# A change to a kernel

A Trainium2 kernel in Tile. Each change is traced through the code before it is run; then its result is given, and at the end why.

## The inputs

From the reference program:

~~~python
D_MODEL = 2048
BATCH = 1
SEQ = 512
DEPTH = 1
CTX_LEN = 256
GRID_W = 64
MIX_WIDTH = D_MODEL
POOL_WIDTH = 3 * MIX_WIDTH // 4
SSM_WIDTH = MIX_WIDTH - POOL_WIDTH
POOL_WINDOWS = (2, 4, 8, 16)
N_POOL_GROUPS = len(POOL_WINDOWS)
POOL_GROUP = POOL_WIDTH // N_POOL_GROUPS
SSM_GROUP = 16
N_SSM_GROUPS = SSM_WIDTH // SSM_GROUP
SSM_STATE = 64
D_FF = 5632
CONV_K = 3
DT_MIN, DT_MAX = 1e-3, 1e-1
EPS = 1e-6
kernel_name = "hybrid_pool_s5_prefix_dit_block"
_drawn_inputs = setup_inputs
def setup_inputs(seed: int = 0) -> dict:
    key = jax.random.key(seed)
    ks = jax.random.split(key, 26)
    f32 = jnp.float32
    nrm = lambda k, shape, s: jax.random.normal(k, shape, f32) * s
    G, P, H = N_SSM_GROUPS, SSM_STATE, SSM_GROUP
    a_im_base = jnp.pi * jnp.arange(P, dtype=f32)
    return {
        "x": nrm(ks[0], (BATCH, SEQ, D_MODEL), 1.0),
        "c": nrm(ks[1], (BATCH, D_MODEL), 1.0),
        "ctx": nrm(ks[2], (BATCH, CTX_LEN, D_MODEL), 1.0),
        "c_ctx": nrm(ks[3], (D_MODEL,), 1.0),
        "w_ada": nrm(ks[4], (DEPTH, D_MODEL, 6 * D_MODEL), 0.5 * D_MODEL ** -0.5),
        "b_ada": nrm(ks[5], (DEPTH, 6 * D_MODEL), 0.02),
        "w_in": nrm(ks[6], (DEPTH, D_MODEL, MIX_WIDTH), D_MODEL ** -0.5),
        "w_pool": nrm(ks[7], (DEPTH, N_POOL_GROUPS, POOL_GROUP, POOL_GROUP), POOL_GROUP ** -0.5),
        "pool_scale": 1.0 + nrm(ks[8], (DEPTH, POOL_WIDTH), 0.02),
        "ssm_a_re": -0.5 + nrm(ks[9], (DEPTH, 2, G, P), 0.01),
        "ssm_a_im": a_im_base + nrm(ks[10], (DEPTH, 2, G, P), 0.01),
        "ssm_log_dt": jax.random.uniform(ks[11], (DEPTH, 2, G), f32, math.log(DT_MIN), math.log(DT_MAX)),
        "ssm_b_re": nrm(ks[12], (DEPTH, 2, G, P, H), (2 * H) ** -0.5),
        "ssm_b_im": nrm(ks[13], (DEPTH, 2, G, P, H), (2 * H) ** -0.5),
        "ssm_c_re": nrm(ks[14], (DEPTH, 2, G, H, P), P ** -0.5),
        "ssm_c_im": nrm(ks[15], (DEPTH, 2, G, H, P), P ** -0.5),
        "ssm_d": nrm(ks[16], (DEPTH, SSM_WIDTH), 1.0),
        "w_glu": nrm(ks[17], (DEPTH, SSM_WIDTH, SSM_WIDTH), SSM_WIDTH ** -0.5),
        "w_out": nrm(ks[18], (DEPTH, MIX_WIDTH, D_MODEL), MIX_WIDTH ** -0.5),
        "g_pre_mix": 1.0 + nrm(ks[19], (DEPTH, D_MODEL), 0.02),
        "g_post_mix": 1.0 + nrm(ks[20], (DEPTH, D_MODEL), 0.02),
        "g_pre_ffn": 1.0 + nrm(ks[21], (DEPTH, D_MODEL), 0.02),
        "g_post_ffn": 1.0 + nrm(ks[22], (DEPTH, D_MODEL), 0.02),
        "w_up": nrm(ks[23], (DEPTH, D_MODEL, 2 * D_FF), D_MODEL ** -0.5),
        "w_conv": nrm(ks[24], (DEPTH, CONV_K, CONV_K, 2 * D_FF), 1.0 / CONV_K),
        "w_down": nrm(ks[25], (DEPTH, D_FF, D_MODEL), D_FF ** -0.5),
    }
def setup_inputs(seed=0):
    import zlib
    import numpy as np
    out = dict(_drawn_inputs(seed))
    spreads = {}
    factors = {'ctx': 64.0,
     'c_ctx': 64.0,
     'pool_scale': 8.0,
     'ssm_a_re': 64.0,
     'ssm_a_im': 43.272,
     'ssm_log_dt': 49.936,
     'ssm_b_re': 59.224,
     'ssm_b_im': 64.0,
     'ssm_c_re': 57.904,
     'ssm_c_im': 63.184,
     'g_pre_mix': 8.0,
     'g_post_mix': 8.0,
     'g_pre_ffn': 18.704,
     'g_post_ffn': 32.967}
    for name, (base, spread) in spreads.items():
        noise = np.random.default_rng([zlib.crc32(name.encode()), seed]).standard_normal(out[name].shape)
        drawn = base * np.exp(spread * noise) if base else spread * noise
        out[name] = __import__('jax').numpy.asarray(drawn.astype(out[name].dtype))
    for name, factor in factors.items():
        out[name] = (out[name] * factor).astype(out[name].dtype)
    return out
~~~

## The kernel

This version passes the check below. Parts that the changes do not touch are left out, as marked.

~~~python
import math
from contextlib import ExitStack
import numpy as np
import concourse.bass as bass
import concourse.tile as tile
from concourse import mybir
import concourse._compat as _compat
def _warn_once_fixed(msg, *args, **kwargs):
    pass
_compat.warn_once_per_call_stack = _warn_once_fixed
try:
    _compat.log.warn_once_per_call_stack = _warn_once_fixed
# ... lines 13 to 18 left out
AF = mybir.ActivationFunctionType
OP = mybir.AluOpType
D = 2048
KT = 16
NCTX = 256
NLAT = 512
G, P, H = 32, 64, 16
DFF = 5632
NP = DFF // 128
EPS = 1e-6
T = 8
NCH = 96
# ... lines 31 to 44 stand in the diff
            else:
# ... lines 46 to 68 stand in the diff
        assert k == key, (k, key)
        self.made[self.i] = None
        self.i += 1
        return hi, lo
class Threads:
    def __init__(self, share):
        self.th, self.page, self.share, self.debt = [], 0, share, 0.0
    def add(self, gen, prio=2):
        t = [gen, self.page, False, prio]
        self.th.append(t)
        self.th.sort(key=lambda u: u[3])
        return t
    def _step(self, t):
        try:
            c, lag = next(t[0])
            t[1] = self.page + lag
            return c
        except StopIteration:
            t[2] = True
            self.th.remove(t)
            return 0.0
    def tick(self, us=5.2):
        self.page += us / 5.2
        left = us * self.share - self.debt
        for t in list(self.th):
            while not t[2] and t[1] <= self.page and left > 0:
                left -= self._step(t)
        self.debt = max(0.0, -left)
    def drain(self):
        self.finish(*list(self.th))
    def finish(self, *ts):
        for t in ts:
            while not t[2]:
                self.page = max(self.page, t[1])
                self._step(t)
def emit(tc, A, out, xs_dram, dbg=None):
    nc = tc.nc
    V, S, PO, PE = nc.vector, nc.scalar, nc.gpsimd, nc.tensor
    es = ExitStack()
    es.enter_context(tc.manual_schedule())
    sb = es.enter_context(tc.tile_pool(name="sb", bufs=1))
    ps = es.enter_context(tc.tile_pool(name="ps", bufs=8, space=bass.MemoryType.PSUM))
    ring = es.enter_context(tc.tile_pool(name="ring", bufs=1))
# ... lines 112 to 114 left out
    def dump(name, ap):
        if dbg is not None and name in dbg:
            nc.sync.dma_start(dbg[name], ap)
    def shaped(t, shape, parts=slice(0, 128)):
        n = 1
        for x in shape:
            n *= x
        assert n <= 1024
        v = t[parts, :n]
        if len(shape) == 2:
            v = v.rearrange("p (a b) -> p a b", a=shape[0])
        elif len(shape) == 3:
            v = v.rearrange("p (a b c) -> p a b c", a=shape[0], b=shape[1])
        elif len(shape) == 4:
            v = v.rearrange("p (a b c d) -> p a b c d", a=shape[0], b=shape[1], c=shape[2])
        return v
    def pg(name, shape=(1024,), dt=F32, parts=128):
        return shaped(sb.tile([128, 1024], dt, name=name, tag="pg", bufs=NPG), shape, slice(0, parts))
    def bank(name, cols=512, parts=128):
        t = ps.tile([128, 512], F32, name=name, tag="bank")
# ... lines 135 to 142 stand in the diff
        PE.matmul(o, ahi, bhi, start=start, stop=False)
        PE.matmul(o, ahi, blo, start=False, stop=False)
        PE.matmul(o, alo, bhi, start=False, stop=stop)
    pages = [(("ws", i), A["w_ssm"][i]) for i in range(8)]
    GLU = 3
    GO = (3, 2, 1, 0)
    BO = [3 * g + k for g in GO for k in range(3)]
    pages += [(("wp", 2 * b + j), A["w_inp"][2 * b + j]) for b in BO for j in range(2)]
    for g in GO:
        pages.append((("wq", g, 0), A["w_pool"][g, :, 0:768]))
        pages.append((("wq", g, 1), A["w_pool"][g, :, 768:1152]))
    for d in range(4):
        for i in range(6):
            if (d, i) == (3, GLU):
                pages += [(("wg", k), A["w_glu"][k]) for k in range(2)]
            pages.append((("wo", d, i), A["w_out1"][d, 5 - i]))
    pages += [(("wo2", d, i), A["w_out2"][d, i]) for d in range(4) for i in range(2)]
    NH = 2
    for tp_ in range(2):
        pages += [(("uh", tp_, i, j), A["w_up"][i, j]) for i in range(NH) for j in range(4)]
    sched = []
    downs = [("D", g, d) for g in range(NGRP - 1) for d in range(4)]
    for i in range(NP):
        sched.append(("U", i))
        if GRP < i < NP - 2 and i != NP - GRP + 2:
            sched.append(downs.pop(0))
# ... lines 169 to 183 stand in the diff
    nc.scalar.dma_start(colp[:], A["cols"])
    bcol, gcol, ccol = colp[:, 0:6, :], colp[:, 6:10, :], colp[:, 10:12, :]
    ssp = pg("ssp", (3, 32))
    nc.scalar.dma_start(ssp, A["ssm_s"])
    srow = pa.tile([128, 2048], F32, name="srow")
    ident = cst("ident", [128, 128])
    nc.scalar.dma_start(ident[:], A["ident"])
    pscol = cst("pscol", [128, 12])
    rcnt = pa.tile([128, 4, 16], F32, name="rcnt")
    hmask = cst("hmask", [128, 16])
    sbr = pg("sbr", (2, 32, 16))
    BBt = pa.tile([128, 1040], F32, name="bb")
    V.memset(BBt[:, 1024:], 0.0)
    BB = BBt[:, :1024].rearrange("p (r g h) -> p r g h", r=2, g=32)
    PIOt = pa.tile([128, 1024], F32, name="pio")
# ... lines 199 to 201 left out
    lpt = pa.tile([128, 1024], F32, name="lp4")
# ... lines 203 to 209 left out
    S.activation(scol[:, :, 0], ccol[:, 0, :], AF.Copy)
    S.activation(scol[:, :, 1], ccol[:, 1, :], AF.Copy)
# ... lines 212 to 219 left out
    tb = p0.tile([128, 32, 16], F32, name="tb")
    PWp = pg("pw", (9, 2, 32))
    def Z(i):
        return sm[:, i, :]
    def ptt(o, a, b, op):
        PO.tensor_tensor(o, a, b, op=op)
    def pts(o, a, s1, op0, s2=None, op1=None):
        if s2 is None:
            PO.tensor_scalar(o, a, s1, None, op0=op0)
        else:
            PO.tensor_scalar(o, a, s1, s2, op0=op0, op1=op1)
# ... lines 231 to 237 left out
    def exp_acc(o, x, t1, t2, t3, t4):
# ... lines 239 to 249 left out
        for e in (t3, t3, t1):
            pts(t4, e, 127.0, OP.add, 8388608.0, OP.mult)
            PO.tensor_copy(smi[:], t4)
            ptt(o, o, smi[:].bitcast(F32), OP.mult)
    are, aim, ldt = ssp[:, 0, :], ssp[:, 1, :], ssp[:, 2, :]
# ... lines 255 to 271 left out
        S.activation(Z(6), Z(1), AF.Sin, scale=0.5)
# ... lines 273 to 346 left out
        V.tensor_tensor(t, r, r, op=OP.mult)
        V.tensor_tensor(t, t, v, op=OP.mult)
        V.tensor_scalar(t, t, -0.5, 1.5, op0=OP.mult, op1=OP.add)
        V.tensor_tensor(r, r, t, op=OP.mult)
# ... lines 351 to 421 left out
        V.tensor_tensor(hc[q][1], xc[q], hc[q][0].bitcast(F32), op=OP.subtract)
    ul, uc2 = [None] * 4, [None] * 2
    wcur = {}
    def u_piece(q, j, gb, ctx):
# ... lines 426 to 435 left out
        whi, wlo = wcur[0]
# ... lines 437 to 511 left out
    def gpair_load(nt):
        gpair[nt] = p0.tile([128, 2, 1024], F32, name="adag", tag="adak", bufs=3)
# ... lines 514 to 516 left out
        for hf in range(2):
            V.scalar_tensor_tensor(scr[:], g[:, hf], 1.0, srow[:, hf * 1024:(hf + 1) * 1024], op0=OP.mult,
                                   op1=OP.mult, accum_out=gacc[:, 2 * hf, 0, nt:nt + 1])
    NGP = 7
    at(31, cond_rows)
    for nt, r in enumerate((34, 35, 36, 37, 38, 39, 40)):
        at(r, lambda nt=nt: gpair_dot(nt))
    for nt, r in enumerate((32, 32, 33, 34, 35, 36, 37)):
        at(r, lambda nt=nt: gpair_load(nt))
# ... lines 526 to 529 left out
    W.dahead = 0
# ... lines 531 to 546 left out
    W.dahead = 1
# ... lines 548 to 550 left out
    p1 = ph1.enter_context(tc.tile_pool(name="p1", bufs=1))
# ... lines 552 to 554 left out
    upad = p1.tile([128, 528], F32, name="up")
# ... lines 556 to 568 left out
        for c0 in (0, 16):
# ... lines 570 to 579 left out
    def front():
# ... lines 581 to 646 left out
        def y_mm(u):
            gb, hf = divmod(u, 2)
# ... lines 649 to 657 left out
        def y_act(u):
            gb, hf = divmod(u, 2)
# ... lines 660 to 679 left out
        def cl_build(u):
# ... lines 681 to 683 left out
            ts = [p1.tile([128, 528], F32, name="cm", tag="ps2", bufs=2)[:, :512].rearrange(
# ... lines 685 to 755 left out
    def u_block(b):
        o = bank(f"ub{b}")
        for j in range(2):
            whi, wlo = W.get(("wp", 2 * b + j))
            for k in range(8):
                h = hT[8 * j + k]
                c = slice(k * 128, (k + 1) * 128)
                mm3(o, whi[:, c], wlo[:, c], h[:, 0, :], h[:, 1, :], j == 0 and k == 0, j == 1 and k == 7)
                if k % 2 == 1 and (j == 0 or k < 7):
                    bg.tick(1.3)
            if j == 0 and b == BO[-1]:
                bg.finish(*pb_t)
                phs[0] = bg.add(phsplit(GO[0]), 1)
        u = upad
        bg.finish(*pb_t[-1:])
        S.activation(u[:, 8:520], o, AF.Copy)
        t = bg.add(pool_block(b, u), 1)
        bg.tick(1.3)
        return t
    def pool_block(b, u):
        gi = b // 3
        w = WINS[gi]
        yield 0.0, 0.2
        cur, lo, hi = u, -8, 520
        st = 1
        while st < w:
            a = p1.tile([128, 528], F32, name="ps2", tag="ps2", bufs=2)
            dl, dr = (1, 0) if st == 1 else (st // 2, st // 2)
            lo2, hi2 = lo + dl, hi - dr
            V.tensor_tensor(a[:, lo2 + 8:hi2 + 8], cur[:, lo2 + 8 - dl:hi2 + 8 - dl],
                            cur[:, lo2 + 8 + dr:hi2 + 8 + dr], op=OP.add)
            cur, lo, hi = a, lo2, hi2
# ... lines 788 to 790 left out
        if n % 2 == 0:
            pblk[n // 2] = pg(f"p{b}", (2, 512))
# ... lines 793 to 795 left out
        V.scalar_tensor_tensor(p, sw, 1.0 / w, uu, op0=OP.mult, op1=OP.subtract)
        n = w // 2
        V.tensor_tensor(p[:, 0:n], sw[:, 0:n], rcnt[:, gi, 0:n], op=OP.mult)
        V.tensor_tensor(p[:, 0:n], p[:, 0:n], uu[:, 0:n], op=OP.subtract)
        if n > 1:
            e = slice(512 - n + 1, 512)
            V.tensor_tensor(p[:, e], sw[:, e], rcnt[:, gi, 8:8 + n - 1], op=OP.mult)
            V.tensor_tensor(p[:, e], p[:, e], uu[:, e], op=OP.subtract)
        yield 1.0, 0
    def phsplit(gi):
        for k in range(3):
            b = 3 * gi + k
            t = pg(f"ph{b}", (2, 512), F32R)
# ... lines 809 to 811 left out
            S.activation(t[:, 0, :], src, AF.Copy)
            V.tensor_tensor(t[:, 1, :], src, t[:, 0, :].bitcast(F32), op=OP.subtract)
            yield 0.6, 0
    def pool_group(gi):
        os = [bank(f"pp{gi}{db}") for db in range(3)]
        for j in range(2):
            whi, wlo = W.get(("wq", gi, j))
            for db in range(3):
                for k in ((0, 1), (2,))[j]:
                    c = slice((k - 2 * j) * 384 + db * 128, (k - 2 * j) * 384 + db * 128 + 128)
                    t = phl[3 * gi + k]
                    mm3(os[db], whi[:, c], wlo[:, c], t[:, 0, :], t[:, 1, :], k == 0, k == 2)
            if j == 0:
                bg.tick(3.9)
        bg.add(pool_evict(gi, os), 1)
        bg.tick(2.0)
    def pool_evict(gi, os):
        for db in range(3):
            b = 3 * gi + db
            m = pg(f"mx{b}", (2, 512), F32R)
            mixT[b] = m
            S.activation(m[:, 0, :], os[db], AF.Copy, scale=pscol[:, b:b + 1])
            V.scalar_tensor_tensor(m[:, 1, :], os[db], pscol[:, b:b + 1], m[:, 0, :].bitcast(F32), op0=OP.mult,
                                   op1=OP.subtract)
            yield 0.65, 0
    acol = cst("acol", [128, 4, 16])
    gv_state = [0]
# ... lines 839 to 845 stand in the diff
            V.scalar_tensor_tensor(scr[:, :512], tiles[x][:], 1.0, row(qf), op0=OP.mult,
                                   op1=OP.mult, accum_out=gacc[:, qf, c, nt:nt + 1])
            tiles[x] = None
            yield x
    PEQ = [(1, q) for q in range(4)] + [(2, q) for q in range(2)]
    def pe_mod():
        for w, q in PEQ:
            o = bank("mod")
            for j in range(4):
                ts = [gvload(A["ada_m"][w - 1, q, j, :, g]) for g in range(4)]
                yield 0.0, 0.5
                for g in range(4):
                    PE.matmul(o[32 * g:32 * g + 32, :], ccol[:, 0, 4 * j + g:4 * j + g + 1].to_broadcast([128, 32]),
                              ts[g][:], start=j == 0, stop=j == 3)
                yield 0.0, 1.0
            row = p1.tile([128, 528], F32, name="mrow", tag="ps2", bufs=2)
            S.activation(row[:, :512], o, AF.Copy)
            tp = bank("modt", 8)
            for k in range(4):
                PE.matmul(tp[:, 2 * k:2 * k + 2], row[:, k * 128:(k + 1) * 128], sel[:], start=True, stop=True)
            sl = slice(4 * q, 4 * q + 4)
# ... lines 867 to 872 left out
    def gemv():
        todo = [(0, n, qf) for n in range(16) for qf in range(4)][4 * NGP:]
        todo += [(2, n, qf) for n in range(8, 16) for qf in range(4)]
        yield from pe_mod()
        for x in gv_dots(todo, lambda qf: srow[:, qf * 512:(qf + 1) * 512]):
            c, nt, qf = todo[x]
            gv_state[0] = 4 * NGP + x + 1
            if nt == 15 and qf == 3:
                gfin(c, slice(0, 16) if c == 0 else slice(8, 16))
            yield 0.75, 0
    def gfin(c, sl):
# ... lines 884 to 889 left out
        elif c == 2:
# ... lines 891 to 893 left out
    def wout_block(d):
        if d % 2 == 0:
            for t in range(4):
                macc[t][d // 2] = pg(f"macc{t}{d}", (2, 512))
        os = [bank(f"wo{d}{t}") for t in range(4)]
        for i in range(6):
            if (d, i) == (3, GLU):
                second_half()
            if d == 3 and i > 3:
                W.ahead = i - 2
            whi, wlo = W.get(("wo", d, i))
            for t in range(4):
                for k in range(2):
                    m = mixT[2 * (5 - i) + k]
                    mm3(os[t], m[:, 0, t * 128:(t + 1) * 128], m[:, 1, t * 128:(t + 1) * 128],
                        whi[:, k * 512:(k + 1) * 512], wlo[:, k * 512:(k + 1) * 512], i == 0 and k == 0,
                        i == 5 and k == 1)
                if t == 1 or (t == 3 and i < 5):
                    bg.tick(2.6)
        for t in range(4):
            S.activation(macc[t][d // 2][:, d % 2, :], os[t], AF.Copy)
        bg.tick(2.6)
    def glu():
        os = [bank(f"glu{cb}") for cb in range(4)]
        for j in range(2):
            whi, wlo = W.get(("wg", j))
            for cb in range(4):
                for k in range(2):
                    c = slice(k * 512 + cb * 128, k * 512 + cb * 128 + 128)
                    y = yTr[2 * j + k]
                    mm3(os[cb], whi[:, c], wlo[:, c], y[:, 0, :], y[:, 1, :], j == 0 and k == 0, j == 1 and k == 1)
            bg.tick()
        bg.add(glu_evict(os), 0)
    def glu_evict(os):
        for cb in range(4):
            s = p1.tile([128, 528], F32, name="sg", tag="ps2", bufs=2)
            S.activation(s[:, :512], os[cb], AF.Sigmoid)
            V.tensor_tensor(s[:, :512], s[:, :512], yT[cb // 2][:, cb % 2, :], op=OP.mult)
            m = pg(f"mx{12 + cb}", (2, 512), F32R)
            mixT[12 + cb] = m
            S.activation(m[:, 0, :], s[:, :512], AF.Copy)
# ... lines 935 to 949 stand in the diff
    def second_half():
        bg.finish(phs["scan"], fr_t)
        pcx["es"].close()
        P3["es"] = ExitStack()
        P3["p"] = p3 = P3["es"].enter_context(tc.tile_pool(name="p3", bufs=1))
        P3["arow"] = [t.rearrange("p (a b) -> p a b", a=2) for t in (BBt[:, :1024], PIOt[:])]
        while gv_state[0] < 64:
            bg._step(gv_t)
        glu()
        P3["ar_t"] = bg.add(rows_of(0, P3["arow"], p3, "dg", 1), 0)
        def loads():
            yield 0.0, 2
# ... lines 962 to 966 left out
    h2 = [None] * KT
    st8 = cst("st8", [128, 4, 16])
    def rows_rstd(a, c, n):
        V.tensor_reduce(a[:, :, 12], a[:, :, c:c + n], op=OP.add, axis=mybir.AxisListType.X)
        rstd_of(a[:, :, 12], a[:, :, 13], a[:, :, 14], a[:, :, 15])
        return [a[:, k, 14:15] for k in range(a.shape[1])]
    def gate_piece(acc, row, t, d, o, eng):
        m = acc[t][d // 2][:, d % 2, :]
        V.tensor_tensor(m, m, o, op=OP.add)
# ... lines 976 to 978 left out
        yield 0.65 if eng is V else 0.0, 0
    xin = {}
    def load_xin(t, j):
        xin[t, j] = P3["p"].tile([128, 1024], F32, name="xin", tag="xin", bufs=4)
        nc.sync.dma_start(xin[t, j][:], A["x_nat"][t, :, j * 1024:(j + 1) * 1024])
    def block_end(rep, d, os):
        bg.finish(P3["ar_t"])
        for t in range(2):
            yield from gate_piece(macc, P3["arow"], 2 * rep + t, d, os[t], V if d == 3 or (rep == 1 and d >= 3) else PO)
    def flat(a):
        return a.rearrange("p a b -> p (a b)")
    def norm_pair(rep):
        ts = (2 * rep, 2 * rep + 1)
        a = st8[:, 2 * rep:2 * rep + 2, :]
        bg.finish(P3["ld_t"])
        rs = rows_rstd(a, 0, 4)
        yield 1.0, 0
        for t in ts:
            for j in range(2):
                x = xin[t, j][:]
                m = flat(macc[t][j])
                if True:
                    V.scalar_tensor_tensor(x, m, rs[t % 2], x, op0=OP.mult, op1=OP.add)
# ... lines 1002 to 1007 left out
        rs = rows_rstd(a, 4, 2)
        yield 1.0, 0
        for t in ts:
            for j in range(2):
                m = flat(macc[t][j])
                if j == 0:
                    S.activation(m, xin[t, j][:], AF.Copy, scale=rs[t % 2])
                else:
                    V.tensor_scalar(m, xin[t, j][:], rs[t % 2], None, op0=OP.mult)
# ... lines 1017 to 1020 left out
        if rep == 0:
            bg.finish(gv_t)
        cs = slice(rep * 256, rep * 256 + 256)
        for kk in range(8):
            o = bank("h2p") if rep == 0 else h2b[kk % 4]
            for k in range(2):
                kt = 2 * kk + k
                if rep == 0:
                    h2[kt] = pg(f"h2_{kt}", (2, 512), F32R)
                for t in range(2):
                    src = flat(macc[ts[t]][kt // 8])
# ... lines 1032 to 1034 left out
            for k in range(2):
                kt = 2 * kk + k
                sc, sh = acol[:, 2, kt:kt + 1], acol[:, 1, kt:kt + 1]
                if kk % 2 == 0:
                    S.activation(f[:, k, :], o[:, k * 256:(k + 1) * 256], AF.Identity, scale=sc, bias=sh)
                    S.activation(h2[kt][:, 0, cs], f[:, k, :], AF.Copy)
                else:
                    V.tensor_scalar(f[:, k, :], o[:, k * 256:(k + 1) * 256], sc, sh, op0=OP.mult, op1=OP.add)
                    V.tensor_copy(h2[kt][:, 0, cs], f[:, k, :])
                (PO if rep or kk != 3 else V).tensor_tensor(h2[kt][:, 1, cs], f[:, k, :], h2[kt][:, 0, cs].bitcast(F32),
                                                   op=OP.subtract)
# ... lines 1046 to 1050 left out
    for b in BO:
        pb_t.append(u_block(b))
    ub_done.append(True)
    for n in range(4):
        if n < 3:
            bg.finish(*pb_t[3 * n:3 * n + 6])
            phs[n + 1] = bg.add(phsplit(GO[n + 1]), 1)
        bg.finish(phs[n])
        pool_group(GO[n])
    gv_t[3] = 3
    bg.th.sort(key=lambda u: u[3])
    bg.share = 0.84
    for d in range(4):
        wout_block(d)
    bg.share = 0.95
    np_t, be_t, wo2 = [None] * 2, [], {}
    for rep in range(2):
        for d in range(4):
            bg.finish(*be_t[:-1])
            os = [bank(f"wq{rep}{d}{t}") for t in range(2)]
            for i in range(2):
                if rep == 0:
                    W.ahead = 3 if (d, i) != (3, 1) else 2
                    wo2[d, i] = W.get(("wo2", d, i))
                whi, wlo = wo2[d, i] if rep == 0 else wo2.pop((d, i))
                for t in range(2):
                    tt = 2 * rep + t
                    for k in range(2):
                        m = mixT[12 + 2 * i + k]
                        mm3(os[t], m[:, 0, tt * 128:(tt + 1) * 128], m[:, 1, tt * 128:(tt + 1) * 128],
                            whi[:, k * 512:(k + 1) * 512], wlo[:, k * 512:(k + 1) * 512], i == 0 and k == 0,
                            i == 1 and k == 1)
                    bg.tick(1.3)
            be_t.append(bg.add(block_end(rep, d, os), -1))
        bg.finish(*be_t)
        np_t[rep] = bg.add(norm_pair(rep), -2)
    W.ahead = 1
    bg.finish(np_t[0])
    uh = [[bank(f"uh{i}{j}") for j in range(2)] for i in range(NH)]
    h2b = [bank(f"h2p{k}") for k in range(4)]
    def up_half(tp_):
        cs = slice(tp_ * 256, tp_ * 256 + 256)
        for i in range(NH):
            for j in range(2):
                o = uh[i][j][:, cs]
                for hf in range(2):
                    whi, wlo = W.get(("uh", tp_, i, 2 * j + hf))
                    for k in range(8):
                        h = h2[8 * hf + k]
                        c = slice(k * 128, (k + 1) * 128)
                        mm3(o, whi[:, c], wlo[:, c], h[:, 0, cs], h[:, 1, cs], hf == 0 and k == 0, hf == 1 and k == 7)
                        if k == 3:
                            bg.tick(1.3)
                    bg.tick(1.3)
    up_half(0)
    bg.drain()
    bg.share = 0.65
    dump("d_h2", h2[3].bitcast(F32))
    P3["es"].close()
    ph1.close()
    phA.close()
    ph2 = ExitStack()
    p2 = ph2.enter_context(tc.tile_pool(name="p2", bufs=1))
    wconv = p2.tile([128, 88, 9], F32, name="wconv")
    nc.scalar.dma_start(wconv[:], A["w_conv"])
    zp = [[p2.tile([128, 10, 66], F32, name=f"zp{j}{s}") for s in range(2)] for j in range(2)]
    for j in range(2):
# ... lines 1118 to 1140 stand in the diff
                zz = z[:, dr:dr + 8, dc:dc + 64]
                wcol = wconv[:, ct, tap:tap + 1]
                if tap == 0:
                    V.tensor_scalar(a[:], zz, wcol, None, op0=OP.mult)
                else:
                    V.scalar_tensor_tensor(a[:], zz, wcol, a[:], op0=OP.mult, op1=OP.add)
                if tap == 8:
                    zfree.add((i, j))
                yield 0.65, (1 if tap == 8 and j == 1 else 0)
# ... lines 1150 to 1166 stand in the diff
            for hf in range(2):
                whi, wlo = W.get(("up", i, 2 * j + hf))
                for k in range(8):
                    h = h2[8 * hf + k]
                    c = slice(k * 128, (k + 1) * 128)
                    mm3(o, whi[:, c], wlo[:, c], h[:, 0, :], h[:, 1, :], hf == 0 and k == 0, hf == 1 and k == 7)
                    if k == 3:
                        bg.tick(2.6)
                if hf == 1:
                    while (i - 2, j) not in zfree:
                        bg._step(cth[i - 2])
                    S.activation(zp[j][i % 2][:, 1:9, 1:65], o.rearrange("p (r c) -> p r c", r=8), AF.Copy)
                    if j == 1:
                        cth[i] = bg.add(conv(i))
                bg.tick(2.6)
    def evict(gi, d, os):
        for t in range(4):
            f = facc[t][d // 2][:, d % 2, :]
            if gi == NGRP - 1:
                yield from gate_piece(facc, frow, t, d, os[t], PO)
            elif gi == 0:
                S.activation(f, os[t], AF.Copy)
                yield 0.0, 0
            else:
                V.tensor_tensor(f, f, os[t], op=OP.add)
                yield 0.65, 0
    def down(gi, d):
        if gi == 0 and d % 2 == 0:
            for t in range(4):
# ... lines 1196 to 1202 stand in the diff
                W.ahead = 2 + 2 * j
            whi, wlo = W.get(("dn", gi, d, j))
            for t in range(4):
                for k in range(2):
                    g = gt[GRP * gi + 2 * j + k]
                    mm3(os[t], g[:, 0, t * 128:(t + 1) * 128], g[:, 1, t * 128:(t + 1) * 128],
                        whi[:, k * 512:(k + 1) * 512], wlo[:, k * 512:(k + 1) * 512], j == 0 and k == 0,
                        j == 1 and k == 1)
                if t == 1 or (t == 3 and j == 0):
                    bg.tick(2.6)
        bg.add(evict(gi, d, os), 1)
        bg.tick(2.6)
    W.dahead = 3
    up_half(1)
    W.dahead = 1
    for i in range(NH):
        for j in range(2):
# ... lines 1220 to 1229 stand in the diff
    xin = {}
    def x1_load(n):
        t, j = divmod(n, 2)
        if n < 4:
            x = p2.tile([128, 2, 512], F32R, name="g", tag="g", bufs=8)
            x = x[:].rearrange("p a b -> p (a b)").bitcast(F32)
        else:
            x = pg(f"x1_{t}{j}")
        nc.sync.dma_start(x, xs_dram[t, :, j * 1024:(j + 1) * 1024])
        xin[t, j] = x
    dfw = {}
    def finish_rows(t, r):
        w = 1024 if t < 3 else 512
        for j in range(2):
            f = facc[t][j].rearrange("p a b -> p (a b)")
            for c in range(0, 1024, w):
# ... lines 1246 to 1248 left out
                else:
                    S.activation(fc, fc, AF.Copy, scale=r)
                    PO.tensor_tensor(fc, fc, xin[t, j][:, c:c + w], op=OP.add)
                nc.sync.dma_start(out[t, :, j * 1024 + c:j * 1024 + c + w], fc)
    r = None
    for t in range(4):
        os = {d: bank(f"df{d}") for d in (2, 3)}
        gps = []
        for d in (2, 3):
            for j in range(2):
                if t == 0:
                    dfw[j, d] = W.get(("df", d, j))
                whi, wlo = dfw[j, d]
                for k in range(2):
                    g = gt[NP - GRP + 2 * j + k]
                    mm3(os[d], g[:, 0, t * 128:(t + 1) * 128], g[:, 1, t * 128:(t + 1) * 128],
                        whi[:, k * 512:(k + 1) * 512], wlo[:, k * 512:(k + 1) * 512], j == 0 and k == 0,
                        j == 1 and k == 1)
                if t == 0:
                    bg.tick(1.3)
            gp = gate_piece(facc, frow, t, d, os[d], PO if d == 2 and t < 3 else V)
            next(gp)
            gps.append(gp)
# ... lines 1272 to 1283 left out
def layout(inp):
    def a(n):
        return np.asarray(inp[n])
    def cc(x):
        return np.ascontiguousarray(x)
    def kpage(w, n0, n1, kts):
        K = w.shape[0]
        s = w[:, n0:n1].reshape(K // (128 * kts), kts, 128, n1 - n0)
        return s.transpose(0, 2, 1, 3).reshape(-1, 128, kts * (n1 - n0))
    r = {}
    x = a("x")[0]
    r["x_nat"] = cc(x.reshape(4, 128, D))
    r["xT"] = cc(kpage(x.T, 0, 512, 2).reshape(8, 128, 2, 512))
    r["ctxT"] = cc(kpage(a("ctx")[0].T, 0, 256, 4).reshape(4, 128, 4, 256))
    w = a("w_in")[0]
    r["w_ssm"] = cc(kpage(w, 1536, 2048, 2))
    r["w_inp"] = cc(np.concatenate([kpage(w, b * 128, b * 128 + 128, 8) for b in range(12)]))
    wp = a("w_pool")[0].reshape(4, 3, 128, 384)
    r["w_pool"] = cc(wp.transpose(0, 2, 1, 3).reshape(4, 128, 1152))
    wo = a("w_out")[0]
    r["w_out1"] = cc(np.stack([kpage(wo[:1536], d * 512, d * 512 + 512, 2) for d in range(4)]))
# ... lines 1305 to 1311 stand in the diff
    r["ada_k"] = cc(np.stack([kpage(wa, o + q * 512, o + q * 512 + 512, 4) for q in range(4) for o in (2048, 0)])
                    .reshape(4, 2, 4, 128, 4, 512))
    n = [wa[:, c * 2048:(c + 1) * 2048].T.reshape(16, 128, 2, 1024).transpose(0, 2, 1, 3) for c in (2, 3, 4, 5)]
    r["ada_n"] = cc(np.stack(n))
    r["ada_m"] = cc(np.stack([kpage(wa, o + q * 512, o + q * 512 + 512, 4) for o in (6144, 8192) for q in range(4)])
                    .reshape(2, 4, 4, 128, 4, 512))
    def col(v):
        return v.reshape(-1, 128).T
    ba = a("b_ada")[0]
    cols = [col(ba[c * 2048:(c + 1) * 2048]) for c in range(6)]
    cols += [col(a(k)[0]) for k in ("g_pre_mix", "g_post_mix", "g_pre_ffn", "g_post_ffn")]
    cols += [col(a("c")[0]), col(a("c_ctx"))]
    r["cols"] = cc(np.stack(cols, 1))
    r["c_row"] = cc(np.broadcast_to(a("c")[0][None], (128, 2048)))
    r["pool_scale"] = cc(col(a("pool_scale")[0]))
    wc = a("w_conv")[0].reshape(9, 88, 128)
    r["w_conv"] = cc(wc.transpose(2, 1, 0))
    sm = [a("ssm_a_re")[0].transpose(0, 2, 1).reshape(128, 32), a("ssm_a_im")[0].transpose(0, 2, 1).reshape(128, 32),
          np.repeat(a("ssm_log_dt")[0], 64, axis=0)]
    r["ssm_s"] = cc(np.stack(sm, 1))
    r["ssm_b"] = cc(np.stack([a(k)[0].transpose(0, 2, 1, 3).reshape(128, 32, 16) for k in ("ssm_b_re", "ssm_b_im")], 1))
    r["ssm_c"] = cc(np.stack([a(k)[0].transpose(0, 3, 1, 2).reshape(128, 32, 16) for k in ("ssm_c_re", "ssm_c_im")], 1))
    r["ssm_d"] = cc(np.repeat(a("ssm_d")[0].reshape(8, 4, 16), 32, axis=1).transpose(1, 0, 2))
    r["ident"] = np.eye(128, dtype=np.float32)
    r["hmask"] = cc(np.tile(np.eye(32, 16, dtype=np.float32), (4, 1)))
# ... lines 1337 to 1344 left out
    r["rcnt"] = cc(np.broadcast_to(rc[None], (128, 4, 16)))
    return r
def kernel(**inputs):
    import concourse.bacc as bacc
    from concourse.bass_utils import run_bass_kernel_spmd
    arrays = layout(inputs)
    nc = bacc.Bacc("TRN2", target_bir_lowering=False, num_devices=1)
    A = {k: nc.dram_tensor("in_" + k, v.shape, mybir.dt.from_np(v.dtype), kind="ExternalInput").ap()
# ... lines 1353 to 1355 left out
    with tile.TileContext(nc) as tc:
        emit(tc, A, o, xs)
    r = run_bass_kernel_spmd(nc, [{"in_" + k: v for k, v in arrays.items()}], core_ids=[0])
    return np.asarray(r.results[0]["out"]).reshape(1, NLAT, D)
~~~

## The check

Each version is built for the chip and then run in the instruction-level simulator with its race detector on. The run must end, and the outputs must be finite and agree with the reference within bounds. A version can fail by a data race, a semaphore race, a deadlock, NaN or inf, wrong values, a read of memory that it has not written, or a refusal by the build. The simulator fills memory that was never written with NaN and refuses most reads of bytes that still belong to an earlier tile. Tile gives a tile its slot at its first write; tiles of one tag take their slots in the order in which the code first writes them, while other ready work may be reordered; a deadlock over slots is found when the kernel is built.

## Change 1, to the kernel above

~~~diff
--- before.py
+++ after.py
@@ -31,14 +31,22 @@
 WINS = (2, 4, 8, 16)
 GRP = 4
 NGRP = NP // GRP
+SW = 3
+PW = (16 - 2 * SW) * 64
+NS = 4
+ORD = [*range(SW), *range(8, 8 + SW), *range(SW, 8), *range(8 + SW, 16)]
 class Stream:
     def __init__(self, nc, pool, pages, ahead, dahead, bufs):
         self.nc, self.pool, self.pages, self.ahead, self.dahead = nc, pool, pages, ahead, dahead
         self.bufs = bufs
         self.raws, self.made, self.i = [], [], 0
+        self.pair, self.pairs = {}, {}
     def load(self, upto):
         while len(self.raws) < min(upto, len(self.pages)):
             key, ap = self.pages[len(self.raws)]
+            if key[0][0] == "s":
+                self.raws.append(None)
+                continue
             n = ap.shape[-1]
             if key[:2] == ("uh", 1):
                 raw = self.big("rawb", F32)
@@ -46,23 +54,43 @@
                 raw = self.pool.tile([128, 1024], F32, name="raw", tag="raw", bufs=self.bufs[0])
             self.nc.sync.dma_start(raw[:, :n], ap)
             self.raws.append(raw)
+    def load_pair(self, i, aps):
+        self.pair[i] = [self.pool2.tile([128, SW * 256], F32, name=f"rs{m}", tag=f"rs{m}", bufs=1) for m in range(2)]
+        for t, ap in zip(self.pair[i], aps):
+            self.nc.sync.dma_start(t[:], ap)
     def make(self, upto):
         nc = self.nc
         while len(self.made) < min(upto, len(self.pages)):
             i = len(self.made)
             key, ap = self.pages[i]
             self.load(i + 1 + self.dahead)
-            n = ap.shape[-1]
             raw = self.raws[i]
             self.raws[i] = None
+            c0 = 0
+            if key[0][0] == "s":
+                raw, n = self.pair[key[1]][key[0] in ("sb", "sB")], SW * 256
+                c0 = SW * 128 if key[0] == "sb" else 0
+                if key[0] == "sB":
+                    del self.pair[key[1]]
+            else:
+                n = ap.shape[-1]
             if key[0] in ("df", "wo2"):
                 hi, lo = self.big("wbh"), self.big("wbl")
             else:
                 hi = self.pool.tile([128, 1024], F32R, name="whi", tag="whi", bufs=self.bufs[1])
                 lo = self.pool.tile([128, 1024], F32R, name="wlo", tag="wlo", bufs=self.bufs[2])
-            nc.scalar.activation(hi[:, :n], raw[:, :n], AF.Copy)
-            nc.vector.tensor_tensor(lo[:, :n], raw[:, :n], hi[:, :n].bitcast(F32), op=OP.subtract)
+            nc.scalar.activation(hi[:, c0:n], raw[:, c0:n], AF.Copy)
+            nc.vector.tensor_tensor(lo[:, c0:n], raw[:, c0:n], hi[:, c0:n].bitcast(F32), op=OP.subtract)
             self.made.append((key, hi, lo))
+            if key[0] == "sb":
+                (a11, a12), (a21, a22) = [(t[:, :SW * 128], t[:, SW * 128:]) for t in self.pair[key[1]]]
+                nc.gpsimd.tensor_tensor(a22, a21, a22, op=OP.add)
+                nc.gpsimd.tensor_tensor(a21, a11, a21, op=OP.subtract)
+                nc.gpsimd.tensor_tensor(a11, a22, a11, op=OP.subtract)
+                nc.gpsimd.tensor_tensor(a12, a12, a11, op=OP.subtract)
+            nxt = self.pairs.get(key)
+            if nxt is not None:
+                self.load_pair(*nxt)
     def get(self, key):
         self.make(self.i + 1 + self.ahead)
         k, hi, lo = self.made[self.i]
@@ -135,8 +163,9 @@
         return t[:parts, :cols]
     def cst(name, shape, dt=F32):
         return sb.tile(shape, dt, name=name, tag=name)
+    gvp = []
     def gvload(ap):
-        r = ring.tile([128, 512], F32, name="gv", tag="gv", bufs=4)
+        r = gvp[0].tile([128, 512], F32, name="gv", tag="gv", bufs=gvp[1])
         nc.sync.dma_start(r[:], ap)
         return r
     def mm3(o, ahi, alo, bhi, blo, start, stop):
@@ -169,15 +198,23 @@
     sched += downs + [("D", NGRP - 1, d) for d in range(2)]
     for x in sched:
         if x[0] == "U" and x[1] >= NH:
-            pages += [(("up", x[1], j), A["w_up"][x[1], j]) for j in range(4)]
+            i = x[1]
+            if i < NS:
+                pages += [(("up", i, j), A["w_up"][i, j]) for j in range(4)]
+                continue
+            up = [A["w_up2"][i - NS, j] for j in range(4)]
+            pages += [(("up", i, 0), up[0]), (("sa", i), None), (("up", i, 2), up[2]), (("sb", i), None)]
+            pages += [(("up", i, 1), up[1]), (("up", i, 3), up[3]), (("sA", i), None), (("sB", i), None)]
         elif x[0] == "D":
             pages += [(("dn", x[1], x[2], j), A["w_down"][x[1], x[2], j]) for j in range(2)]
     pages += [(("df", d, j), A["w_down"][NGRP - 1, d, j]) for d in (2, 3) for j in range(2)]
     W = Stream(nc, ring, pages, 1, 1, (2, 2, 2))
+    W.pairs = {("sB", i): (i + 1, [A["w_ups"][i + 1 - NS, m] for m in range(2)]) for i in range(NS, NP - 1)}
     W.big = lambda name, dt=F32R: sb.tile([128, 1024], dt, name=name, tag="pg", bufs=NPG)
     bg = Threads(0.76)
     phA = ExitStack()
     pa = phA.enter_context(tc.tile_pool(name="pa", bufs=1))
+    gvp[:] = [pa, 4]
     ph0 = ExitStack()
     p0 = ph0.enter_context(tc.tile_pool(name="p0", bufs=1))
     colp = cst("colp", [128, 12, 16])
@@ -839,7 +876,7 @@
     def gv_dots(todo, row):
         tiles = []
         for x in range(len(todo)):
-            while len(tiles) < min(x + 4, len(todo)):
+            while len(tiles) < min(x + gvp[1], len(todo)):
                 c, nt, qf = todo[len(tiles)]
                 tiles.append(gvload(A["ada_n"][c, nt, qf // 2][:, qf % 2 * 512:qf % 2 * 512 + 512]))
             c, nt, qf = todo[x]
@@ -935,15 +972,16 @@
             V.tensor_tensor(m[:, 1, :], s[:, :512], m[:, 0, :].bitcast(F32), op=OP.subtract)
             yield 1.2, 0
     def rows_of(c, r, pool, tag, bufs):
-        dgs = pool.tile([128, 1024], F32, name="dg", tag=tag, bufs=bufs)
+        nd = 8 if c == 0 else 4
+        dgs = pool.tile([128, nd * 128], F32, name="dg", tag=tag, bufs=bufs)
         for q in range(4):
             o = bank("rowb")
             for k in range(4):
-                dg = dgs[:, ((4 * q + k) % 8) * 128:((4 * q + k) % 8 + 1) * 128]
+                dg = dgs[:, ((4 * q + k) % nd) * 128:((4 * q + k) % nd + 1) * 128]
                 V.tensor_scalar(dg, ident[:], acol[:, c, 4 * q + k:4 * q + k + 1], None, op0=OP.mult)
             yield 1.0, 0.3
             for k in range(4):
-                dg = dgs[:, ((4 * q + k) % 8) * 128:((4 * q + k) % 8 + 1) * 128]
+                dg = dgs[:, ((4 * q + k) % nd) * 128:((4 * q + k) % nd + 1) * 128]
                 PE.matmul(o[:, k * 128:(k + 1) * 128], ones[:], dg, start=True, stop=True)
             S.activation(r[q // 2][:, q % 2, :], o, AF.Copy)
     P3 = {}
@@ -1118,23 +1156,68 @@
         for s in range(2):
             PO.memset(zp[j][s][:], 0.0)
     gt = [None] * NP
-    frow = [pg(f"frow{j}", (2, 512)) for j in range(2)]
+    gvp[:] = [p2, 2]
+    W.pool2 = p2
+    frow = []
     def gemv5():
-        for hf in range(2):
-            sr = p2.tile([128, 1024], F32, name="srow2", tag="srow2", bufs=1)
-            nc.sync.dma_start(sr[:], A["c_row"][:, hf * 1024:(hf + 1) * 1024])
+        for qf in range(4):
+            sr = p2.tile([128, 512], F32, name="srow2", tag="srow2", bufs=1)
+            nc.sync.dma_start(sr[:], A["c_row"][:, qf * 512:(qf + 1) * 512])
             S.activation(sr[:], sr[:], AF.Silu)
-            todo = [(3, nt, 2 * hf + q) for nt in range(16) for q in range(2)]
-            for x in gv_dots(todo, lambda qf: sr[:, qf % 2 * 512:qf % 2 * 512 + 512]):
+            for x in gv_dots([(3, nt, qf) for nt in range(16)], lambda qf: sr[:]):
                 yield 0.8, 0.5
         gfin(3, slice(0, 16))
-        yield from rows_of(3, frow, p2, "srow2", 1)
+    tt = {}
+    H0, H1 = slice(0, 256), slice(256, 512)
+    def hsums(late):
+        if not late:
+            for n in range(4):
+                t = pg(f"ts{n}", (2, 512), F32R)
+                tt[n] = [t[:, :, H0], t[:, :, H1]]
+            t = p2.tile([128, 512], F32R, name="ts4")
+            tt[4] = [t[:].rearrange("p (a b) -> p a b", a=2)]
+            fl = [q for n in range(5) for q in tt[n]]
+            for p in range(SW):
+                tt["p", p] = fl[3 * p:3 * p + 3]
+        for p in range(SW):
+            k1, k2 = h2o[p], h2o[SW + p]
+            if late:
+                ta = p2.tile([128, 512], F32, name="srow2", tag="srow2", bufs=1)
+                w = [ta[:, H0], ta[:, H1]]
+            else:
+                ta = p2.tile([128, SW * 256], F32, name="rs0", tag="rs0", bufs=1)
+                tb = p2.tile([128, SW * 256], F32, name="rs1", tag="rs1", bufs=1)
+                w = [ta[:, H0], ta[:, H1], tb[:, H0], tb[:, H1]]
+            def full(o, h, c):
+                PO.tensor_tensor(o, h[:, 0, c].bitcast(F32), h[:, 1, c].bitcast(F32), op=OP.add)
+            def split(d, x):
+                PO.tensor_copy(d[:, 0], x)
+                PO.tensor_tensor(d[:, 1], x, d[:, 0].bitcast(F32), op=OP.subtract)
+            full(w[0], k1, H0)
+            full(w[1], k1, H1)
+            if late:
+                PO.tensor_tensor(w[0], w[1], w[0], op=OP.subtract)
+                split(k1[:, :, H1], w[0])
+                continue
+            full(w[2], k2, H1)
+            yield 0.0, 0.3
+            PO.tensor_tensor(w[0], w[1], w[0], op=OP.subtract)
+            PO.tensor_tensor(w[1], w[2], w[1], op=OP.subtract)
+            PO.tensor_tensor(w[0], w[2], w[0], op=OP.subtract)
+            full(w[3], k2, H0)
+            PO.tensor_tensor(w[3], w[3], w[0], op=OP.subtract)
+            yield 0.0, 0.3
+            for d, x in zip(tt["p", p], (w[1], w[0], w[3])):
+                split(d, x)
+            yield 0.0, 0.3
     facc = [[None, None] for _ in range(4)]
     def conv(i):
         res = []
         for j in range(2):
+            while i > 1 - j and not cth[i - 2 + j][2]:
+                bg._step(cth[i - 2 + j])
             z = zp[j][i % 2]
-            a = p2.tile([128, 8, 64], F32, name=f"cv{j}", tag=f"cv{j}", bufs=2)
+            a = p2.tile([128, 8, 64], F32, name=f"cv{j}", tag=f"cv{j}", bufs=2 - j)
             ct = 44 * j + i
             for tap in range(9):
                 dr, dc = divmod(tap, 3)
@@ -1150,17 +1233,95 @@
             res.append(a)
         S.activation(res[1][:], res[1][:], AF.Silu)
         yield 0.0, 0
-        V.tensor_tensor(res[0][:], res[0][:], res[1][:], op=OP.mult)
+        PO.tensor_tensor(res[0][:], res[0][:], res[1][:], op=OP.mult)
         gtl = p2.tile([128, 2, 512], F32R, name="g", tag="g", bufs=8)
         g = gtl[:]
         f = res[0][:].rearrange("p r c -> p (r c)")
-        yield 0.6, 0.5
+        yield 0.0, 1
         S.activation(g[:, 0, :], f, AF.Copy)
         yield 0.0, 0
-        V.tensor_tensor(g[:, 1, :], f, g[:, 0, :].bitcast(F32), op=OP.subtract)
+        PO.tensor_tensor(g[:, 1, :], f, g[:, 0, :].bitcast(F32), op=OP.subtract)
         gt[i] = g
-        yield 0.6, 0
-    cth, zfree = {}, set()
+        yield 0.0, 0
+    h2o = [h2[k] for k in ORD]
+    cth, zfree, summed = {}, set(), set()
+    def csums(i, bk):
+        p16, p23, p57, yy = bk
+        bk.clear()
+        z0, z1 = [zp[j][i % 2][:, 1:9, 1:65] for j in range(2)]
+        ha, hb = slice(0, 4), slice(4, 8)
+        def v(a):
+            return a.rearrange("p (r c) -> p r c", c=64)
+        yield 0.0, 0.4
+        for j in range(2):
+            while (i - 2, j) not in zfree:
+                bg._step(cth[i - 2])
+        S.activation(z0[:, ha], v(p16[:, H0]), AF.Copy)
+        V.tensor_tensor(z1[:, ha], z0[:, ha], v(p16[:, H1]), op=OP.add)
+        V.tensor_tensor(z0[:, hb], z1[:, ha], v(p57[:, H0]), op=OP.add)
+        yield 0.7, 0
+        V.tensor_tensor(z1[:, ha], z1[:, ha], v(p57[:, H1]), op=OP.add)
+        V.tensor_tensor(z1[:, hb], z1[:, ha], v(p57[:, H0]), op=OP.add)
+        yield 0.7, 0
+        V.tensor_tensor(z0, z0, v(p23), op=OP.add)
+        yield 0.7, 0.3
+        V.tensor_tensor(z1, z1, v(yy), op=OP.add)
+        summed.add(i)
+        del p16, p23, p57, yy
+        yield 0.7, 0
+        yield from conv(i)
+    def up7(i):
+        if i - 1 >= NS:
+            while i - 1 not in summed:
+                bg._step(cth[i - 1])
+        bk = [bank(f"u7{n}") for n in range(4)]
+        p16, p23, p57, yy = bk
+        def half(o, key, m, hs, start, stop):
+            whi, wlo = key
+            for p in range(SW):
+                c = slice((m * SW + p) * 128, (m * SW + p + 1) * 128)
+                h = hs(p)
+                mm3(o, whi[:, c], wlo[:, c], h[:, 0], h[:, 1], start and p == 0, stop and p == SW - 1)
+        def plain(o, j, n):
+            whi, wlo = W.get(("up", i, 2 * j + n))
+            nk = PW // 128
+            for k in range(nk):
+                h = h2o[2 * SW + n * nk + k]
+                c = slice(k * 128, (k + 1) * 128)
+                mm3(o, whi[:, c], wlo[:, c], h[:, 0, :], h[:, 1, :], n == 0 and k == 0, j == 1 and n == 1 and k == nk - 1)
+            bg.tick(3.3)
+        plain(p23, 0, 0)
+        w = W.get(("sa", i))
+        half(p16[:, H0], w, 0, lambda p: h2o[p][:, :, H0], True, False)
+        half(p23[:, H0], w, 1, lambda p: h2o[SW + p][:, :, H0], False, False)
+        bg.tick(1.5)
+        plain(yy, 1, 0)
+        w = W.get(("sb", i))
+        half(yy[:, H0], w, 1, lambda p: tt["p", p][2], False, False)
+        bg.tick(0.7)
+        plain(p23, 0, 1)
+        plain(yy, 1, 1)
+        w = W.get(("sA", i))
+        half(p16[:, H1], w, 0, lambda p: tt["p", p][1], False, True)
+        half(p23[:, H1], w, 1, lambda p: h2o[SW + p][:, :, H1], False, True)
+        bg.tick(1.5)
+        w = W.get(("sB", i))
+        half(p57[:, H0], w, 1, lambda p: h2o[p][:, :, H1], True, False)
+        half(p57[:, H1], w, 0, lambda p: tt["p", p][0], False, True)
+        bg.tick(1.0)
+        cth[i] = bg.add(csums(i, bk), 1)
+        if i == NP - 1:
+            h2[:] = [None] * KT
+            h2o.clear()
+            tt.clear()
+            frow.extend(pg(f"frow{j}", (2, 512)) for j in range(2))
+            fr2.append(bg.add(frows(), 0))
+    fr2 = []
+    def frows():
+        bg.finish(g5_t)
+        while NP - 1 not in summed:
+            bg._step(cth[NP - 1])
+        yield from rows_of(3, frow, p2, "srow2", 1)
     def up(i):
         for j in range(2):
             o = bank(f"up{j}")
@@ -1196,7 +1357,7 @@
                 facc[t][d // 2] = pg(f"facc{t}{d}", (2, 512))
         bg.finish(*[cth[i] for i in range(GRP * gi, GRP * gi + GRP)])
         if gi == NGRP - 1:
-            bg.finish(g5_t)
+            bg.finish(*fr2)
         os = [bank(f"dn{t}") for t in range(4)]
         for j in range(2):
             if (gi, d) == (NGRP - 1, 1):
@@ -1220,10 +1381,18 @@
             S.activation(zp[j][i % 2][:, 1:9, 1:65], uh[i][j].rearrange("p (r c) -> p r c", r=8), AF.Copy)
         cth[i] = bg.add(conv(i))
     for x in sched:
-        if x == ("U", 2):
-            g5_t = bg.add(gemv5(), 3)
         if x[0] == "U":
-            if x[1] >= NH:
+            if x[1] == NH:
+                hs_t = bg.add(hsums(False), 0)
+            if x[1] == NS - 1:
+                bg.finish(hs_t)
+                W.load_pair(NS, [A["w_ups"][0, m] for m in range(2)])
+            if x[1] == NS:
+                bg.finish(bg.add(hsums(True), 0))
+                g5_t = bg.add(gemv5(), 3)
+            if x[1] >= NS:
+                up7(x[1])
+            elif x[1] >= NH:
                 up(x[1])
         else:
             down(x[1], x[2])
@@ -1305,7 +1474,11 @@
     r["w_out2"] = cc(np.stack([kpage(wo[1536:], d * 512, d * 512 + 512, 2) for d in range(4)]))
     r["w_glu"] = cc(kpage(a("w_glu")[0], 0, 512, 2))
     wu = a("w_up")[0].reshape(2, 8, 128, 2, NP, 128)
-    r["w_up"] = cc(wu.transpose(4, 3, 0, 2, 1, 5).reshape(NP, 4, 128, 1024))
+    r["w_up"] = cc(wu.transpose(4, 3, 0, 2, 1, 5)[:NS].reshape(NS, 4, 128, 1024))
+    wu = a("w_up")[0].reshape(16, 128, 2, NP, 128)[ORD].transpose(3, 2, 1, 0, 4)[NS:]
+    r["w_ups"] = cc(wu[:, :, :, :2 * SW].reshape(NP - NS, 2, 128, SW * 256))
+    wu = wu[:, :, :, 2 * SW:].reshape(NP - NS, 2, 128, 2, 8 - SW, 128).transpose(0, 1, 3, 2, 4, 5)
+    r["w_up2"] = cc(wu.reshape(NP - NS, 4, 128, PW))
     wd = a("w_down")[0].reshape(NGRP, GRP // 2, 2, 128, 4, 512)
     r["w_down"] = cc(wd.transpose(0, 4, 1, 3, 2, 5).reshape(NGRP, 4, GRP // 2, 128, 1024))
     wa = a("w_ada")[0]
~~~

### Trace

1. Hunks in order.
- Constants: `SW = 3`, `PW = 640`, `NS = 4`, `ORD`.
- `Stream.load` skips keys starting with "s". `load_pair` fills `rs0`/`rs1` (768 columns, bufs=1, `pool2`).
- `make` takes "s" pages from the pair, honours `c0`, and runs four GpSimd sums after "sb".
- `gvload` moves from `ring` (4 bufs) to `gvp`: `pa` with 4, later `p2` with 2.
- Page list: U from 4 up becomes eight pages. `W.pairs` is new.
- `gv_dots` looks ahead by `gvp[1]`. `rows_of` uses `nd` diagonal blocks.
- `gemv5` runs four 512-column quarters. `hsums` makes `tt` (four `pg` pages and `ts4`).
- `conv`: `cv1` drops to one buffer, two V ops move to GpSimd.
- `csums`, `up7`, `frows` are new; `frow` is allocated late.
- `layout`: `w_up` is cut to NS rows; `w_ups` and `w_up2` are new.

2. Layout against indices. `wu.reshape(16,128,2,NP,128)[ORD].transpose(3,2,1,0,4)` has axes (i, j, partition, k, column). `ORD` = 0,1,2, 8,9,10, 3..7, 11..15. The first six k give `w_ups[i-4, j]` of [128, 768]: 384 columns of set k1, then 384 of k2. The other ten reshape to (…,2,5,128) and transpose to (i, j, n, …), so `w_up2[i-4, 2j+n]` is [128, 640] over `h2o[6+5n+k]`. `plain` reads exactly that with `nk = 5`. U 0..3 use only `w_up` rows 0..3. Indices agree.

3. Page order. Listed: up0, sa, up2, sb, up1, up3, sA, sB. `up7` calls `plain(p23,0,0)`, sa, `plain(yy,1,0)`, sb, `plain(p23,0,1)`, `plain(yy,1,1)`, sA, sB: keys 0, sa, 2, sb, 1, 3, sA, sB. The assertion in `get` holds. No other page key begins with "s".

4. Is the algebra right? Name `w_ups` blocks A11,A12 (j=0), A21,A22 (j=1); B11,B12 are k1 at H0,H1; B21,B22 are k2. After "sb": a22=A21+A22=S1, a21=A11−A21=S3, a11=S1−A11=S2, a12=A12−S2=S4. In `hsums`: w0=B12−B11=T1, w1=B22−B12=T3, w0=B22−T1=T2, w3=B21−T2=T4. `tt["p",p]` holds (T3, T2, T4); nine half-pages come from four `pg` pages and `ts4`, exactly 3×3. Late, k1's H1 becomes T1.
 Products: sa gives p16 H0=A11·B11 and adds A12·B21 to p23 H0. sb adds A22·T4 to yy H0. sA gives S2·T2 in p16 H1 and adds S4·B22 to p23 H1. sB gives S1·T1 in p57 H0 and S3·T3 in p57 H1.
 `csums`: z0a=P1; z1a=P1+P6; z0b=z1a+P5; z1a+=P7; z1b=z1a+P5; then p23 and yy are added. Row 1 is A11B11+A12B21 and U2+P5+P3; row 2 is U3+A22(B21−T2) and U3+P5. These are the Winograd identities with the sign of T4 turned. Values are right.

5. Is a weight half overwritten before use? "sa" copies pair[0] columns 0:768 and "sb" copies 384:768 of pair[1] before the GpSimd sums are emitted; "sA"/"sB" come after. sb fills only columns 384 on, and `half(yy…, w, 1, …)` reads c=(3+p)·128, from 384. No unwritten column is read.

6. Written bits. p16: `start` true at p=0 on H0 clears the whole bank's bits; the H1 group starts false, finds bits clear and overwrites. As the Trainium skill on PSUM says, a matmul without the first flag overwrites where the bit is clear. p57 is alike. p23 and yy start over all 512 columns in `plain` n=0, so every later matmul accumulates. No second start falls into any of these banks.

7. PSUM operands: each V add in `csums` has one PSUM input and one SBUF input, and writes fp32 SBUF. The GpSimd ops touch `rs`, `srow2`, `h2`, `tt`, `cv`, `g`, all SBUF. Legal by the skill's engine access table.

8. Pair slots. `load_pair(4)` runs at U3 after `bg.finish(hs_t)`, so the `rs` tiles of `hsums(False)` have all accessors emitted. "sa" of 4 is made one page ahead, at `get(("up",4,0))`; up4's first page is made at the end of up(3), so the pair exists. Middle trip i=20: making sB(20) emits hi/lo, then `load_pair(21)`; nobody reads pair 20 later. Last: `W.pairs` stops at i=42, loading 43. The local `raw` still names the old tile at that time; the passing `gemv5` likewise held `sr` while `rows_of` first wrote `srow2` with one buffer, so a Python name does not hold a slot.

9. Is h2 changed too early? `hsums(True)` is finished at U4, after `up(3)` emitted its matmuls; from there `h2o[p][:, :, H1]` is read only as T1. `hsums(False)` ended at U3, so T2, T3, T4 used the true B12.

10. Banks: eight. `up7(i)` takes four after stepping `cth[i-1]` until `i-1 in summed`, so every reader of the older u7 banks is emitted. The other four serve `down`. Could the next `down` meet an unfinished `evict`? Estimated budget between: `up7` ticks 17.9 µs and `down` ticks 10.4 at share 0.65, about 18.4 against `csums`+`conv` 14.5 and `evict` 2.6. The evict stands before the next `csums` in the list, and the page lag of 1 in `conv` lets it pass. It fits, narrowly; this is the tightest place.

11. Thread loops. `conv(i)` steps `cth[i-2]` for j=0 and `cth[i-1]` for j=1; i=0 tests false both times, i=1 steps only `cth[0]`. `csums(i)` steps i−2. Stepping always goes to a lower index, so no generator re-enters itself. `cv1` with one buffer has its last reader, the GpSimd multiply, emitted before reuse.

12. "g" slots: conv(8) first writes slot of gt[0] late, after its 18 taps; D(0,3) follows U8 and emits its matmuls with about 5 µs of ticks, below the 14.5 needed. The reader is emitted first. i=12 and i=40 repeat the pattern.

13. `pg` pages. New peak 16 h2 + 4 ts + 8 facc = 28. NPG is in left-out lines, but the passing loop holds 16 wo2 + 8 macc + 4 mixT = 28 at the end of rep 0, so 28 fit. `frow` is written after the last `up7` releases h2.

14. `p2` bytes: +6144 (`rs`) +2048 (`ts4`) +4096 (`gv`) −2048 (`srow2`) −2048 (`cv1`) = +8192; `ring` gives back 8192. `pa` gains the same 8192. Totals do not move.

15. `gv` with two buffers: at x the loads reach x+1, two live tiles. `rows_of(3)` with nd=4 reuses blocks per q; the V write follows the PE read in emission. `frows` finishes `g5_t` first, and `bg.finish(*fr2)` precedes the last group's `down`.

16. Weighing: no fault was found. The riskiest new access is bank reuse in `up7`, closed by `while i - 1 not in summed`. What remains is the evict budget of step 10 and GpSimd rounding into F32R in `split`, on which the Trainium skill does not say. The forecast is a pass.

Verdict before the run: it passes the check (chance of passing: 77 in 100).

### Result

The version deadlocked.

~~~text
DeadlockException: Deadlock detected!
Tile whi_17439 (needed by I-17441, InstActivation from kernel.py::82) is waiting for a slot of tag 'whi' (without tag= or offset=, a tile's tag is its name) of pool 'ring' (bufs=2); all of that tag's slots are held by whi_17363, whi_17403.
Tile raw_17481 (needed by I-17482, InstDMACopy from kernel.py::55) is waiting for a slot of tag 'raw' (without tag= or offset=, a tile's tag is its name) of pool 'ring' (bufs=2); all of that tag's slots are held by raw_17401, raw_17437.
Tile dn2_17399 (needed by I-17422, InstMatmult from kernel.py::172) is waiting for a slot of tag 'bank' of pool 'ps' (bufs=8); all of that tag's slots are held by dn0_17317, dn0_17397, dn1_17318, dn1_17398, dn2_17128, dn2_17319, dn3_17129, dn3_17320.
If the tiles on a line above must be live at the same time, raise bufs= for their tag or give some of them another tag.
  line 1529, in kernel: with tile.TileContext(nc) as tc:
~~~

## Trying a fix

The message shows two `down` calls holding eight banks while a third, `dn2_17399`, waits: the first still holds `dn2_17128` and `dn3_17129`, the second all four. The ids from 17317 to 17397 leave no room for an `up7`, so these are consecutive D entries after U 43, likely (9,1), (9,2), (9,3). Each `down` ticks 10.4 at share 0.65, 6.76, while `csums(43)` with `conv` costs about 14.5 and `frows` 4. The change put `csums` at priority 1, ahead of later evictions; `conv` had default 2. So PE meets a bank whose `evict` reader is emitted later; `whi_17439` and `raw_17481` wait behind PE. Earlier evictions must be emitted before new banks. Finishing them in `down` also covers U/D pairs, where step 10 trusts a budget; restoring a priority would not guarantee it.

~~~diff
--- before.py
+++ after.py
@@ -1317,5 +1317,5 @@
             frow.extend(pg(f"frow{j}", (2, 512)) for j in range(2))
             fr2.append(bg.add(frows(), 0))
-    fr2 = []
+    fr2, dn_t = [], []
     def frows():
         bg.finish(g5_t)
@@ -1359,4 +1359,5 @@
         if gi == NGRP - 1:
             bg.finish(*fr2)
+        bg.finish(*dn_t)
         os = [bank(f"dn{t}") for t in range(4)]
         for j in range(2):
@@ -1372,5 +1373,5 @@
                 if t == 1 or (t == 3 and j == 0):
                     bg.tick(2.6)
-        bg.add(evict(gi, d, os), 1)
+        dn_t.append(bg.add(evict(gi, d, os), 1))
         bg.tick(2.6)
     W.dahead = 3
~~~

Every older `dn` bank now has its reader emitted before four new ones are named, so at most four of them meet four `u7` banks. `evict` depends on no later thread, and `frow` is finished before group 10. Forced steps spend no tick budget, so `conv` advances slightly earlier, still short of the `g` slot limit in step 12. Left are a hidden later fault, such as a tail slot or the changed arithmetic, and the left-out lines. A pass is likelier than not. Chance of passing: 74 in 100.

The patched version passed the check.

The run confirms that the deadlock is gone and that no second fault showed; it does not fix which `down` calls were involved, and the patched version was not run on a chip. The count of calls in the try was wrong: by the message three `down` calls share the eight banks. The first holds two, the second four, and the third holds `dn0_17397` and `dn1_17398` while it waits for its own `dn2_17399`. The patch cures the fault. It orders a little more than the slots ask for: in the tail, once the `u7` banks are read, `bg.finish(*dn_t)` also completes the newest eviction, whose four banks would fit beside four new ones. The change itself stays whole.

## Why change 1 failed

Each engine runs in emission order here, so the read that frees a bank must not stand behind work that itself waits for the matmul that needs its slot. Emitting the read before that matmul ensures this. The slot rule comes from the message. Before the change `bg.add(evict(gi, d, os), 1)` outranked `bg.add(conv(i))` at the default 2; the hunk that adds `csums` at 1 took that protection away, and nothing in `down` replaced it.

On a chip. The build stops while the instructions are being ordered, so no program exists and nothing reaches a chip.

The trace in hindsight. Step 10 reached the right place and closed it with "It fits, narrowly". It assumed that each `down` is followed by an `up7`. It never ran the last trips of `sched`: `GRP < i < NP - 2` pops 37 of 40 entries, so with the two of the last group five `down`s stand in a row.

It also relied on "The evict stands before the next `csums` in the list", without looking at the earlier `csums`, which now shares priority 1 and stands ahead, nor at `frows` at 0. The kernel listing and the hunks show both.

A budget is also no guarantee: unlike `up7`, which steps `cth[i - 1]` in a loop, `down` had no line that runs the evictions that free its banks. Step 16 did list the evict budget as what remains, but ranked the bank reuse in `up7` as riskier; the guard it named there, `while i - 1 not in summed`, protects only the `u7` banks. The patched version puts the missing line into `down`.

To carry over. When a change alters the priority or cost of background threads that free PSUM banks, run the schedule's tail as well as its steady middle, and check that the freeing reads cannot end up behind work that waits for the banks. A line that finishes the freeing thread before the banks are taken again is a sure way; a time budget holds only as far as it has been counted through every stretch of the schedule.
